# Transformer layer with two gated attention branches and two gated FFNs

A Trainium2 kernel in Tile, and a series of changes to it. Each change is traced through the code, then its result is given.

The kernel runs a gated FFN, a mixer with two attention branches, an output projection, a second gated FFN and a final norm on 1024 rows of 1024 features. FFN and mixer input products use a seven-product block scheme whose operands are split into high and low float32r parts by `split` and multiplied by `mm3` into PSUM, and intermediate rows travel through DRAM tiles. In the attention phase `run` advances generator jobs in a software pipeline: a job computes scores and softmax when it starts, transposes its probabilities two steps later, multiplies them by the values three steps later, and in branch B normalises and transposes the result into `y` around the fourth step. Within a step the newest job is advanced first. Buffers are tagged tiles with a fixed number of slots per tag; the recorded reads and writes of each tile give the semaphores that order the engines and decide when a slot is released.

## The inputs

The reference program's inputs, by name, type and shape:

~~~text
x: float32 [1, 1024, 1024]
ffn1_norm: float32 [1, 1024]
ffn1_w_in: float32 [1, 1024, 5632]
ffn1_w_out: float32 [1, 2816, 1024]
mix_norm: float32 [1, 1024]
w_mix_in: float32 [1, 1024, 5120]
b_gate: float32 [1, 2048]
rel_bias_a: float32 [1, 8, 257]
lambda_q1: float32 [1, 64]
lambda_k1: float32 [1, 64]
lambda_q2: float32 [1, 64]
lambda_k2: float32 [1, 64]
subln_g: float32 [1, 128]
t5_bias: float32 [4, 32]
w_branch_a: float32 [1, 512, 1024]
w_branch_b: float32 [1, 512, 1024]
w_o: float32 [1, 1024, 1024]
ffn2_norm: float32 [1, 1024]
ffn2_w_in: float32 [1, 1024, 5632]
ffn2_w_out: float32 [1, 2816, 1024]
final_norm: float32 [1024]
~~~

## The kernel

This version passes the check below.

~~~python
import math
from contextlib import ExitStack
import concourse.bass as bass
import concourse.tile as tile
from concourse import mybir
from concourse.masks import make_identity
from concourse._compat import with_exitstack
F32 = mybir.dt.float32
F32R = mybir.dt.float32r
AF = mybir.ActivationFunctionType
ALU = mybir.AluOpType
PSUM = bass.MemoryType.PSUM
DRAM = bass.MemoryType.DRAM
P = 128
S = 1024
D = 1024
NT = S // P
KT = D // P
HALF = 512
FF = 2816
NF = FF // P
NK = NF // 2
A_HEADS, A_DIM = 8, 64
B_HEADS, B_DIM = 4, 64
REL_CLIP = 128
EPS = 1e-6
BIG = 1e30
LAMBDA_INIT = 0.8 - 0.6 * math.exp(0.0)
QA, KA, VA, QB, KB, VB, GATE = 0, 512, 1024, 1536, 2048, 2560, 3072
T5_RUNS = [
    (-1023, -91, 15), (-90, -64, 14), (-63, -46, 13), (-45, -32, 12),
    (-31, -23, 11), (-22, -16, 10), (-15, -12, 9), (-11, -8, 8),
    (-7, -7, 7), (-6, -6, 6), (-5, -5, 5), (-4, -4, 4), (-3, -3, 3),
    (-2, -2, 2), (-1, -1, 1), (0, 0, 0), (1, 1, 17), (2, 2, 18), (3, 3, 19),
    (4, 4, 20), (5, 5, 21), (6, 6, 22), (7, 7, 23), (8, 11, 24),
    (12, 15, 25), (16, 22, 26), (23, 31, 27), (32, 45, 28), (46, 128, 29),
]
RAW, WU, TF, TT = 10, 10, 10, 3
WA = 640
EA = 768
WB = 1024
HEADS = 5
SKEW = 32
EB = 1152
@with_exitstack
def hybrid_layer_kernel(ctx, tc, x, ffn1_norm, ffn1_w_in, ffn1_w_out, mix_norm, w_mix_in,
                        b_gate, rel_bias_a, lambda_q1, lambda_k1, lambda_q2, lambda_k2,
                        subln_g, t5_bias, w_branch_a, w_branch_b, w_o, ffn2_norm,
                        ffn2_w_in, ffn2_w_out, final_norm, out):
    nc = tc.nc
    x, out = x[0], out[0]
    w_mix = w_mix_in[0]
    const = ctx.enter_context(tc.tile_pool(name="const", bufs=1))
    small = ctx.enter_context(tc.tile_pool(name="small", bufs=4))
    sb = ctx.enter_context(tc.tile_pool(name="sb", bufs=1))
    dram = ctx.enter_context(tc.tile_pool(name="dram", bufs=1, space=DRAM))
    def big(shape, name, dtype=F32R):
        return sb.tile(shape, dtype, tag="big", bufs=14, name=name)
    def raw_tile(shape, name="raw", dtype=F32):
        return sb.tile(shape, dtype, tag="raw", bufs=RAW, name=name)
    def unit(shape, name="unit"):
        return sb.tile(shape, F32R, tag="w", bufs=WU, name=name)
    def temp(shape, name="temp"):
        return sb.tile(shape, F32, tag="f", bufs=TF, name=name)
    def wtemp(shape, name, dtype=F32):
        return sb.tile(shape, dtype, tag="t", bufs=TT, name=name)
    def branch_unit(shape, name):
        return wtemp(shape, name, F32R)
    ident = const.tile([P, P], F32, name="ident")
    make_identity(nc, ident)
    junk = const.tile([P, D], mybir.dt.bfloat16, name="junk")
    neg_half = const.tile([P, 1], F32, name="neg_half")
    nc.vector.memset(neg_half, -0.5)
    def split(src, hi, lo, scale=None, on_pool=False):
        if scale is None:
            nc.scalar.copy(out=hi, in_=src)
        else:
            nc.scalar.activation(out=hi, in_=src, func=AF.Copy, scale=scale)
        h = hi.bitcast(F32)
        if scale is None:
            (nc.gpsimd if on_pool else nc.vector).tensor_tensor(out=lo, in0=src, in1=h, op=ALU.subtract)
        else:
            nc.vector.scalar_tensor_tensor(out=lo, in0=src, scalar=scale, in1=h,
                                           op0=ALU.mult, op1=ALU.subtract)
    def split_units(src, make=unit, on_pool=False):
        hi, lo = (make(list(src.shape), n) for n in ("whi", "wlo"))
        split(src, hi, lo, on_pool=on_pool)
        return hi, lo
    def add(out_, a, b, op=ALU.add):
        nc.vector.tensor_tensor(out=out_, in0=a, in1=b, op=op)
    def w_cols(w, c0, n, k0=0, nk=KT):
        return w.rearrange("(k p) f -> p k f", p=P)[:, k0:k0 + nk, c0:c0 + n]
    def load(src, tile_):
        nc.sync.dma_start(out=tile_, in_=src)
        return tile_
    def move(eng, dst, src):
        eng.dma_start(out=dst.bitcast(F32), in_=src.bitcast(F32))
    def mm3(ps, a, b, first, last, shared=False):
        nc.tensor.matmul(ps, a[0], b[0], start=first, stop=False, skip_group_check=shared)
        nc.tensor.matmul(ps, a[0], b[1], start=False, stop=False, skip_group_check=shared)
        nc.tensor.matmul(ps, a[1], b[0], start=False, stop=last, skip_group_check=shared)
    def load_gain(g, eng=nc.gpsimd):
        t = sb.tile([P, D], F32, tag="gain", bufs=1, name="gain")
        eng.dma_start(out=t, in_=g.partition_broadcast(P))
        return t
    def rsqrt(v, tag="r", bufs=4):
        r = small.tile([P, 1], F32, tag=tag, bufs=bufs, name="r")
        nc.gpsimd.tensor_tensor(out=r, in0=v, in1=neg_half, op=ALU.pow)
        return r
    def halves(xt):
        return [xt[:, :HALF], xt[:, HALF:]]
    def store_rows(dst, xt):
        for d in range(2):
            nc.sync.dma_start(out=dst[:, d * HALF:(d + 1) * HALF], in_=xt[d])
    PRODUCTS = (("A11", "B11", "q"), ("S1", "T1", "r"), ("A12", "B21", "s"), ("S2", "T2", "q"),
                ("S4", "B22", "r"), ("S3", "T3", "q"), ("A22", "N4", "q"))
    U_OPS = ("A11", "A12", "S1", "S2", "S3", "S4", "A22")
    def new_u(names):
        return {n: tuple(big([P, 4, HALF], f"{n}{c}") for c in "hl") for n in names}
    class Row:
        def __init__(self, x):
            self.x, self.ssq = x, small.tile([P, 2], F32, tag="rsq", bufs=10, name="rsq")
        def take(self, d=None):
            c = slice(0, D) if d is None else slice(d * HALF, (d + 1) * HALF)
            nc.scalar.activation(out=junk[:, :c.stop - c.start], in_=self.x[:, c], func=AF.Square, scale=D ** -0.5,
                                 accum_out=self.ssq[:, d or 0:(d or 0) + 1])
        def scale(self, gain):
            v = small.tile([P, 1], F32, tag="v", name="v")
            nc.vector.tensor_scalar(out=v, in0=self.ssq[:, 0:1], scalar1=EPS, scalar2=None, op0=ALU.add)
            nc.vector.scalar_tensor_tensor(out=self.x, in0=self.x, scalar=rsqrt(v), in1=gain,
                                           op0=ALU.mult, op1=ALU.mult)
        def take_right(self, gain):
            self.take(1)
            r = self.x[:, HALF:]
            add(r, r, gain[:, HALF:], ALU.mult)
        def scale_halves(self, gain):
            v = small.tile([P, 1], F32, tag="v", name="v")
            nc.vector.scalar_tensor_tensor(out=v, in0=self.ssq[:, 0:1], scalar=EPS, in1=self.ssq[:, 1:2],
                                           op0=ALU.add, op1=ALU.add)
            r = rsqrt(v)
            left, right = halves(self.x)
            nc.scalar.activation(out=right, in_=right, func=AF.Copy, scale=r)
            nc.vector.scalar_tensor_tensor(out=left, in0=left, scalar=r, in1=gain[:, :HALF],
                                           op0=ALU.mult, op1=ALU.mult)
    def put(u, name, t, rows, ps):
        tr = ps.tile([P, 4, P], F32, tag="tr", bufs=2, name="tr")
        for k in range(4):
            nc.tensor.transpose(tr[:, k, :], rows[:, k * P:(k + 1) * P], ident)
        split(tr, *(v[:, :, t * P:(t + 1) * P] for v in u[name]))
    def norm0(t, row0, u, ps):
        for d, name in enumerate(("A11", "A12")):
            put(u, name, t, halves(row0.x)[d], ps)
    def norm1a(t, row0, row1, u, ps):
        (a11, a12), (a21, a22) = halves(row0.x), halves(row1.x)
        s1 = temp([P, HALF], "s1")
        add(s1, a21, a22)
        add(a21, a11, a21, ALU.subtract)
        put(u, "S1", t, s1, ps)
        add(a11, s1, a11, ALU.subtract)
        add(a12, a12, a11, ALU.subtract)
        put(u, "S2", t, a11, ps)
        put(u, "S4", t, a12, ps)
    def norm1b(t, row1, u, ps):
        put(u, "S3", t, halves(row1.x)[0], ps)
        put(u, "A22", t, halves(row1.x)[1], ps)
    def weight_ops(blocks, shape):
        t = {}
        def diff(name, a, b):
            t[name] = wtemp(shape, name)
            add(t[name], a, b, ALU.subtract)
            return t[name]
        def get(name):
            if name == "T1":
                diff("T1", blocks["B12"], blocks["B11"])
            elif name == "T2":
                diff("T2", blocks["B22"], t["T1"])
            elif name == "T3":
                diff("T3", blocks["B22"], blocks["B12"])
            elif name == "N4":
                diff("N4", blocks["B21"], t["T2"])
            return split_units(t[name] if name in t else blocks[name])
        return get
    class Combine:
        def __init__(self, ps, shape, sink):
            self.ps, self.shape, self.sink, self.held, self.chains = ps, shape, sink, {}, {}
            self.spill = False
        def acc(self, m):
            name = "p" if self.spill and m == 0 else PRODUCTS[m][2]
            first = name not in self.chains
            if first:
                n = math.prod(self.shape[1:])
                full = self.ps.tile([P, HALF], F32, tag="mm", bufs=6, name="prod")[:, :n]
                self.chains[name] = (full if len(self.shape) == 2 else
                                     full.rearrange("p (a b) -> p a b", a=self.shape[1]))
            return self.chains[name], first
        def after(self, m, p):
            def hold(name):
                self.held[name] = temp(self.shape, name)
                nc.scalar.copy(out=self.held[name], in_=p)
            def give(name, th, blk):
                h = self.held[name]
                add(h, p, h)
                self.sink(th, blk, h)
            if self.spill and m == 0:
                hold("p1")
            elif self.spill and m < 4:
                name, args = (None, ("c22",), ("c11", 0, 0), ("c12",))[m][0], ((0, 0) if m == 2 else None)
                self.held[name] = temp(self.shape, name)
                add(self.held[name], p, self.held["p1"])
                if args:
                    self.sink(*args, self.held[name])
            elif self.spill and m == 6:
                give("p1", 1, 0)
            elif m in (0, 1, 3):
                hold(("c11", "c22", None, "c12")[m])
            elif m == 2:
                give("c11", 0, 0)
            elif m < 6:
                give(*(("c12", 0, 1), ("c22", 1, 1))[m - 4])
            else:
                self.sink(1, 0, p)
    later = []
    def flush():
        while later:
            later.pop()()
    class Pair:
        def __init__(self, w, c1, c2, u, ps, sink, spill=False):
            self.w, self.c, self.u = w, (c1, c2), u
            self.sums = Combine(ps, [P, HALF], sink)
            self.todo = list(range(len(PRODUCTS)))
            self.spill = spill
            self.sums.spill = spill
        def product(self, m, get):
            an, bn, _ = PRODUCTS[m]
            w = get(bn)
            acc, first = self.sums.acc(m)
            for k in range(4):
                mm3(acc, [v[:, k, :] for v in w], [v[:, k, :] for v in self.u[an]],
                    first and k == 0, k == 3, not first)
            self.sums.after(m, acc)
        def load(self, n):
            return load(w_cols(self.w, self.c[n], P), raw_tile([P, KT, P]))
        def head(self):
            r1 = self.load(0)
            get = weight_ops({"B11": r1[:, :4], "B21": r1[:, 4:]}, [P, 4, P])
            for m in (0, 2):
                self.product(m, get)
                self.todo.remove(m)
        def rest(self):
            r1, r2 = (self.load(n) for n in range(2))
            get = weight_ops({"B11": r1[:, :4], "B21": r1[:, 4:], "B12": r2[:, :4], "B22": r2[:, 4:]},
                             [P, 4, P])
            for n, m in enumerate(self.todo[:-1]):
                self.product(m, get)
                if n == 0:
                    flush()
            later.append(lambda: self.product(self.todo[-1], get))
    def run_all(gen):
        for _ in gen:
            pass
    def ffn_in(w_in, u, ps, extra=None):
        silu, hid = [], {}
        def put(name, i, src):
            nc.sync.dma_start(out=h_ops[name][i], in_=src)
        def hidden(j, th):
            i, odd = j // 2, j % 2
            if (th, odd) != (1, 0):
                put(("A11", "A22" if th else "A12")[odd], i, hid[j, th])
            if not (odd and th):
                return
            a11, a21, a12, a22 = (hid.pop(k) for k in ((j - 1, 0), (j - 1, 1), (j, 0), (j, 1)))
            s1, s2 = temp([P, HALF], "hs1"), temp([P, HALF], "hs2")
            add(s1, a21, a22)
            put("S1", i, s1)
            add(a21, a11, a21, ALU.subtract)
            put("S3", i, a21)
            add(s2, s1, a11, ALU.subtract)
            put("S2", i, s2)
            add(a12, a12, s2, ALU.subtract)
            put("S4", i, a12)
        begun = drams(HEADS, [P, HALF], "gb")
        keeps = []
        def make_sink(j):
            keep = {}
            keeps.append(keep)
            def sink(th, blk, ap):
                if blk == 0:
                    dst = temp([P, HALF], "gate") if th else ap
                    silu.append(nc.scalar.activation(out=dst, in_=ap, func=AF.Silu))
                    ap = dst
                if j < HEADS and (th, blk) == (0, 0):
                    nc.sync.dma_start(out=begun[j], in_=ap)
                    return
                keep[th, blk] = ap
                if (th, 0) in keep and (th, 1) in keep:
                    hid[j, th] = h = keep[th, 1]
                    nc.vector.tensor_tensor(out=h, in0=h, in1=keep[th, 0], op=ALU.mult)
                    hidden(j, th)
            return sink
        pairs = [Pair(w_in, j * P, FF + j * P, u, ps, make_sink(j)) for j in range(NF)]
        for p in pairs[:HEADS]:
            p.head()
            yield
        for j, p in enumerate(pairs):
            if j < HEADS:
                keeps[j][0, 0] = load(begun[j], temp([P, HALF], "gb"))
            if extra and j in (5, 8, 11, 14):
                with tc.issue_after(silu[-1].ins):
                    next(extra, None)
            p.rest()
    OUT = {"P1": ("A11", "B11", "q", 0, 0), "P2": ("A12", "B21", "s", 0, 0), "P3": ("S4", "B22", "r", 0, 1),
           "P4": ("A22", "N4", "q", 1, 0), "P5": ("S1", "T1", "r", 1, 1), "P6": ("S2", "T2", "q", 0, 1),
           "P7": ("S3", "T3", "q", 1, 1),
           "W00": ("M0", "B1", "q0", 0, 0), "W01": ("M0", "B2", "q1", 0, 1), "W11": ("M1", "B2", "q2", 1, 1),
           "W10": ("M1", "B1", "q3", 1, 0)}
    FFN_ORDER = ("P1", "P5", "P6", "P3", "P7", "P2", "P4")
    WO_ORDER = ("W00", "W01", "W11", "W10")
    FFN_LOADS = {(0, 0): (("B11", 0, 8),), (0, 1): (("B11", 8, 11), ("B12", 0, 4)),
                 (0, 3): (("B12", 4, 8),), (0, 7): (("B12", 8, 11),),
                 (1, 0): (("B22", 0, 4),), (1, 4): (("B22", 4, 8),), (1, 8): (("B22", 8, 11),),
                 (3, 0): (("B21", 0, 4),), (3, 4): (("B21", 4, 8),), (3, 8): (("B21", 8, 11),)}
    WO_LOADS = {(0, 0): (("B1", 0, 8),), (0, 4): (("B2", 0, 8),)}
    def out_projection(w_out, operand, order, loads, scale, x_src, x_dst, ps,
                       early, mid, late, last=False):
        plain = order == WO_ORDER
        wv = w_out.rearrange("(i two p) d -> two p i d", two=1 if plain else 2, p=P)
        nk = wv.shape[2]
        blocks, banks, begun, complete = {}, {}, set(), set()
        steps = []
        rows, whole = [[[None, None] for _ in range(4)] for _ in range(2)], [None] * 4
        def load_block(name, i0, i1):
            n = 2 if name == "B11" else 4
            for j0 in range(i0, i1, n):
                r = min(n, i1 - j0)
                b = raw_tile([P, 2, HALF], name) if n == 2 else big([P, 4, HALF], name, F32)
                dh = int(name[-1]) - 1
                nc.sync.dma_start(out=b[:, :r], in_=wv[0 if plain else int(name[1]) - 1][
                    :, j0:j0 + r, dh * HALF:(dh + 1) * HALF])
                for i in range(r):
                    blocks[name, j0 + i] = b[:, i, :]
        def weight(name, i):
            if plain:
                return blocks[name, i]
            b11, b12, b21, b22 = (blocks.get((n, i)) for n in ("B11", "B12", "B21", "B22"))
            if name in ("T1", "T2"):
                add(b11, b12 if name == "T1" else b22, b11, ALU.subtract)
            elif name == "T3":
                add(b12, b22, b12, ALU.subtract)
            return {"B11": b11, "T1": b11, "T2": b11, "B21": b21, "N4": b21, "B22": b22, "T3": b12}[name]
        def prepare(th, dh):
            for t in range(4):
                if th:
                    whole[t] = whole[t] or raw_tile([P, D], "xc")
                    rows[1][t] = halves(whole[t])
                elif t % 2 == 0 and rows[0][t][1 - dh] is None:
                    xu = big([P, 2, 2, HALF], "x", F32)
                    for n in range(4):
                        rows[0][t + n // 2][n % 2] = xu[:, n // 2, n % 2, :]
                load(x_src[4 * th + t][:, dh * HALF:(dh + 1) * HALF], rows[th][t][dh])
        for m, name in enumerate(order):
            an, bn, chain, th, dh = OUT[name]
            first = chain not in banks
            c = slice(dh * HALF, (dh + 1) * HALF)
            if first:
                banks[chain] = [ps.tile([P, HALF], F32, tag=tag, bufs=n, name="po") for tag, n in
                                (("mm", 6), ("mm", 6)) + ((("mm", 6),) * 2 if chain[0] == "q" else (("tr", 2),) * 2)]
            if m == len(order) - 1 and last:
                early()
            for i in range(nk):
                for args in loads.get((m, i), ()):
                    load_block(*args)
                steps.append((split_units(operand(an, i)), split_units(weight(bn, i))))
                if bn == "B21":
                    add(blocks[bn, i], blocks[bn, i], blocks["B11", i], ALU.subtract)
                if m == len(order) - 1 and i == nk - 2:
                    continue
                for t in range(4):
                    for n, (a, w) in enumerate(steps):
                        mm3(banks[chain][t], [v[:, t * P:(t + 1) * P] for v in a], w,
                            first and i == 0, i == nk - 1 and n == len(steps) - 1, not first)
                steps.clear()
                if m == 0 and i == 0:
                    flush()
                if i == (nk - 1) // 2 and (th, dh) not in begun:
                    begun.add((th, dh))
                    prepare(th, dh)
            done = (th, dh) not in [OUT[o][3:] for o in order[m + 1:]]
            for t in range(4):
                xt = rows[th][t][dh]
                nc.vector.scalar_tensor_tensor(out=xt, in0=banks[chain][t], scalar=scale, in1=xt,
                                               op0=ALU.mult, op1=ALU.add)
                if done and not th:
                    nc.sync.dma_start(out=x_dst[t][:, c], in_=xt)
            if done:
                complete.add((th, dh))
                if th:
                    (mid if dh else late)(whole)
                elif (0, 1 - dh) in complete and not last:
                    early()
    def drams(n, shape, name, dtype=F32):
        return [dram.tile(shape, dtype, name=f"{name}{i}") for i in range(n)]
    def stored(name, i, c=slice(0, HALF)):
        if name != "A11":
            return load(h_ops[name][i][:, c], temp([P, c.stop - c.start], "ha"))
        if i % 4 == 0:
            stored.tile = big([P, 4, HALF], "ha", F32)
        return load(h_ops[name][i], stored.tile[:, i % 4, :])
    def renorm(x_dst, gain, u, ps, projection, extra_heads=0):
        row0, row1 = [], []
        def early():
            u.update(new_u(("A11", "A12")))
            for t in range(4):
                row0.append(Row(load(x_dst[t], raw_tile([P, D], "xt"))))
            for t in range(4):
                row0[t].take()
                row0[t].scale(gain)
                norm0(t, row0[t], u, ps)
        def mid(rows):
            for t in range(4):
                row1.append(Row(rows[t]))
                nc.sync.dma_start(out=x_dst[4 + t][:, HALF:], in_=rows[t][:, HALF:])
                row1[t].take_right(gain)
        def late(rows):
            u.update(new_u(("S1", "S2", "S4")))
            for t in range(4):
                nc.sync.dma_start(out=x_dst[4 + t][:, :HALF], in_=rows[t][:, :HALF])
                row1[t].take(0)
                row1[t].scale_halves(gain)
                for _ in range(1 + extra_heads * (t == 0)):
                    next(projection, None)
                norm1a(t, row0[t], row1[t], u, ps)
            next(projection, None)
            u.update(new_u(("S3", "A22")))
            for t in range(4):
                norm1b(t, row1[t], u, ps)
        return early, mid, late
    h_ops = {n: drams(NK, [P, HALF], f"h{n}") for n in U_OPS}
    x_part = drams(NT, [P, D], "xp")
    x_mid = drams(NT, [P, D], "xm")
    x_mix = drams(NT, [P, D], "xx")
    q_d = drams(8, [P, 2, S], "q", F32R)
    k_d = drams(8, [P, 2, S], "k", F32R)
    kx_d = drams(8, [P, 2, S], "kx", F32R)
    va_d = dram.tile([S, 2 * HALF], F32R, name="va")
    vb_d = dram.tile([S, HALF], F32, name="vb")
    g_d = drams(2 * KT, [P, S], "g")
    ta_d = drams(KT, [P, S], "ta")
    diag_a = dram.tile([A_HEADS, SKEW, EA], F32, name="diag_a")
    diag_b = dram.tile([B_HEADS, SKEW, EB], F32, name="diag_b")
    rows = lambda a: [a[t * P:(t + 1) * P, :] for t in range(NT)]
    gsub = const.tile([P, 1], F32, name="gsub")
    bg = const.tile([P, 16], F32, name="bg")
    neg_lam = const.tile([P, 1], F32, name="neg_lam")
    lams = []
    def setup(ps):
        def stage(shape, name):
            return sb.tile(shape, F32, tag="gain", bufs=1, name=name)
        def negate(dst, src):
            nc.gpsimd.tensor_scalar(out=dst, in0=src, scalar1=-1.0, scalar2=None, op0=ALU.mult)
        for q, k in ((lambda_q1, lambda_k1), (lambda_q2, lambda_k2)):
            qk = []
            for v in (q, k):
                vt = small.tile([P, B_DIM], F32, tag="lv", bufs=2, name="lv")
                nc.gpsimd.dma_start(out=vt, in_=v[0].partition_broadcast(P))
                qk.append(vt)
            dot = small.tile([P, 1], F32, tag="dot", name="dot")
            nc.vector.tensor_tensor_reduce(out=qk[0], in0=qk[0], in1=qk[1], scale=1.0, scalar=0.0,
                                           op0=ALU.mult, op1=ALU.add, accum_out=dot)
            lams.append(dot)
        nc.gpsimd.dma_start(out=gsub, in_=subln_g[0].rearrange("(p o) -> p o", o=1))
        nc.gpsimd.tensor_scalar(out=gsub, in0=gsub, scalar1=1.0 - LAMBDA_INIT, scalar2=None, op0=ALU.mult)
        bg_rows = stage([16, P], "bg_rows")
        nc.gpsimd.dma_start(out=bg_rows, in_=b_gate[0].rearrange("(j p) -> j p", p=P))
        trb = ps.tile([P, 4, P], F32, tag="tr", bufs=2, name="trb")
        nc.tensor.transpose(trb[:, 0, :16], bg_rows, ident[:16, :16])
        nc.vector.tensor_copy(out=bg, in_=trb[:, 0, :16])
        def spread(src, heads, n):
            return bass.AP(src.tensor, src.offset, [[n, heads], [0, P // heads], [1, n]])
        def write_rows(diag, heads, length, src, e0, e1):
            r = P // heads
            for c in range(SKEW // r):
                nc.gpsimd.dma_start(out=diag[:, c * r:(c + 1) * r, e0:e1], in_=src)
        yield
        ea = stage([P, EA], "ea")
        n_clip = EA - (2 * REL_CLIP + 1)
        nc.gpsimd.dma_start(out=ea[:, n_clip:], in_=spread(rel_bias_a[0], A_HEADS, 2 * REL_CLIP + 1))
        negate(ea[:, n_clip:], ea[:, n_clip:])
        nc.gpsimd.tensor_copy(out=ea[:, :n_clip], in_=ea[:, n_clip:n_clip + 1].to_broadcast([P, n_clip]))
        write_rows(diag_a, A_HEADS, EA, ea, 0, EA)
        yield
        tb = small.tile([P, 32], F32, tag="tb", bufs=1, name="tb")
        nc.gpsimd.dma_start(out=tb, in_=spread(t5_bias, B_HEADS, 32))
        for e0, e1 in ((0, EB - HALF), (EB - HALF, EB)):
            eb = stage([P, EB - HALF], "eb")
            for lo, hi, b in T5_RUNS:
                i0, i1 = max(lo + 1023, e0), min(hi + 1024, e1)
                if i0 < i1:
                    negate(eb[:, i0 - e0:i1 - e0], tb[:, b:b + 1].to_broadcast([P, i1 - i0]))
            write_rows(diag_b, B_HEADS, EB, eb[:, :e1 - e0], e0, e1)
            yield
    with tc.tile_pool(name="ps1", bufs=1, space=PSUM) as ps:
        u = new_u(U_OPS)
        gain = load_gain(ffn1_norm[0], nc.scalar)
        ffn1 = ffn_in(ffn1_w_in[0], u, ps, setup(ps))
        row0, row1 = [], []
        for t in range(4):
            row0.append(Row(load(rows(x)[t], raw_tile([P, D], "xt"))))
            row0[t].take()
            row0[t].scale(gain)
            norm0(t, row0[t], u, ps)
        for t in range(4):
            next(ffn1, None)
            row1.append(Row(load(rows(x)[4 + t], raw_tile([P, D], "xt"))))
            row1[t].take()
            row1[t].scale(gain)
            norm1a(t, row0[t], row1[t], u, ps)
        next(ffn1, None)
        for t in range(4):
            norm1b(t, row1[t], u, ps)
        run_all(ffn1)
        u2 = {}
        def project_v(br, c0):
            rw = [load(w_cols(w_mix, c0, HALF, 2 * r, 2), raw_tile([P, 2, HALF])) for r in range(4)]
            gets = [weight_ops({"B11": rw[q][:, :, :256], "B12": rw[q][:, :, 256:],
                                "B21": rw[2 + q][:, :, :256], "B22": rw[2 + q][:, :, 256:]},
                               [P, 2, 256]) for q in range(2)]
            def make_sink(a):
                def sink(th, blk, ap):
                    t0 = 4 * th + 2 * a
                    if br == 1:
                        if (th, blk) == (1, 0):
                            o = temp([P, 2, 256], "vo")
                            nc.scalar.copy(out=o, in_=ap)
                            ap = o
                        nc.sync.dma_start(out=vb_d[t0 * P:(t0 + 2) * P, blk * 256:(blk + 1) * 256].rearrange(
                            "(s p) c -> p s c", p=P), in_=ap)
                        return
                    for s in range(2):
                        o = sb.tile([P, HALF], F32R, tag="f", bufs=TF, name="vo")
                        hi = bass.AP(o.tensor, o.offset, [o.ap[0], [256, 2], [192, 2], [1, 64]])
                        lo = bass.AP(o.tensor, o[:, 64:65].offset, [o.ap[0], [256, 2], [64, 2], [1, 64]])
                        src = ap[:, s, :].rearrange("p (a b d) -> p a b d", a=2, b=2)
                        split(src, hi, lo)
                        move(nc.sync, va_d[(t0 + s) * P:(t0 + s + 1) * P, blk * HALF:(blk + 1) * HALF], o)
                return sink
            ch = [Combine(ps, [P, 2, 256], make_sink(a)) for a in range(2)]
            for ms in ((0, 1), (2, 3), (4, 5), (6,)):
                ops = {}
                for a in range(2):
                    for m in ms:
                        an, bn, _ = PRODUCTS[m]
                        if a == 0:
                            ops[m] = [g(bn) for g in gets]
                        acc, first = ch[a].acc(m)
                        for s in range(2):
                            c = slice((2 * a + s) * P, (2 * a + s + 1) * P)
                            for k in range(4):
                                mm3(acc[:, s, :], [v[:, k, c] for v in u2[an]],
                                    [v[:, k % 2, :] for v in ops[m][k // 2]],
                                    first and s == 0 and k == 0, k == 3, not (first and s == 0))
                        ch[a].after(m, acc)
        def qk_sink(n):
            def sink(th, blk, ap):
                hi = sb.tile([P, HALF], F32R, tag="f", bufs=TF, name="qkh")
                own = (th, blk) != (1, 0)
                lo = ap if own else temp([P, HALF], "qkl")
                split(ap, hi, lo, scale=-0.125 if blk == 0 else None)
                lo = lo.bitcast(F32R)
                for c, v in enumerate((hi, lo)):
                    for d, dst in enumerate((k_d, kx_d) if blk else (q_d,)):
                        move(nc.sync, dst[n][:, c ^ d, th * HALF:(th + 1) * HALF], v)
            return sink
        def gate_sink(j):
            def sink(th, blk, ap):
                dst = ap if (th, blk) != (1, 0) else temp([P, HALF], "sig")
                nc.scalar.activation(out=dst, in_=ap, func=AF.Sigmoid, bias=bg[:, KT * blk + j:KT * blk + j + 1])
                nc.sync.dma_start(out=g_d[KT * blk + j][:, th * HALF:(th + 1) * HALF], in_=dst)
            return sink
        def mixer_in():
            pairs = []
            for n in range(8):
                q0, k0 = (QA, KA) if n < 4 else (QB, KB)
                pairs.append(Pair(w_mix, q0 + (n % 4) * P, k0 + (n % 4) * P, u2, ps, qk_sink(n)))
            pairs += [Pair(w_mix, GATE + j * P, GATE + D + j * P, u2, ps, gate_sink(j), j < 2) for j in range(KT)]
            for p in pairs[8:15]:
                p.head()
                yield
            for n, p in enumerate(pairs[10:15] + pairs[8:10] + pairs[:8] + pairs[15:]):
                p.rest()
                if n in (10, 11):
                    flush()
                    project_v(n - 10, (VA, VB)[n - 10])
        gain = load_gain(mix_norm[0])
        mix = mixer_in()
        out_projection(ffn1_w_out[0], stored, FFN_ORDER, FFN_LOADS, 0.5, rows(x), x_mid, ps,
                       *renorm(x_mid, gain, u2, ps, mix, 2))
        run_all(mix)
        flush()
    ys = []
    with tc.tile_pool(name="ps2", bufs=1, space=PSUM) as ps:
        e1, e2 = (small.tile([P, 1], F32, tag="le", bufs=2, name="le") for _ in range(2))
        nc.scalar.activation(out=e1, in_=lams[0], func=AF.Exp)
        nc.scalar.activation(out=e2, in_=lams[1], func=AF.Exp)
        nc.vector.tensor_tensor(out=e2, in0=e2, in1=e1, op=ALU.subtract)
        nc.vector.tensor_scalar(out=neg_lam, in0=e2, scalar1=-LAMBDA_INIT, scalar2=None, op0=ALU.add)
        def load_qkv(n, parts=1):
            qs, ks, kl = (big([P, 2, S], name) for name in ("qs", "ks", "kl"))
            for p in range(parts):
                c = slice(p * S // parts, (p + 1) * S // parts)
                for dst, src in ((qs, q_d[n]), (ks, k_d[n]), (kl, kx_d[n])):
                    move(nc.sync, dst[:, :, c],
                         bass.AP(src.tensor, src.offset + c.start, [[S, P], [P * S, 2], [1, S // parts]]))
            return qs, ks, kl
        def load_v(src, n, dtype):
            vt = big([P, NT, 256], "vt", dtype)
            move(nc.sync, vt, src.rearrange("(t p) c -> p t c", p=P)[:, :, n * 256:(n + 1) * 256])
            return vt
        def scores(qkv, h, i, k0, w):
            qs, ks, kl = qkv
            n = 1 if w <= HALF else 2
            wc = w // n
            sc = ps.tile([P, 2, HALF], F32, tag="sc", bufs=2, name="sc")
            c = slice(i * P, (i + 1) * P)
            for m in range(n):
                kc = slice(k0 + m * wc, k0 + (m + 1) * wc)
                nc.tensor.matmul(sc[:, m, :wc], qs[:, h, c], ks[:, h, kc], start=True, stop=False)
                nc.tensor.matmul(sc[:, m, :wc], qs[:, h, c], kl[:, h, kc], start=False, stop=True)
            return sc[:, :n, :wc], n
        def softmax(sc, n, nb, dst, rs):
            mn = small.tile([P, 1], F32, tag="mn", name="mn")
            d3 = dst.rearrange("p (n w) -> p n w", n=n)
            nc.vector.tensor_tensor_reduce(out=d3, in0=sc, in1=nb.rearrange("p (n w) -> p n w", n=n),
                                           scale=1.0, scalar=3e38, op0=ALU.add, op1=ALU.min, accum_out=mn)
            nc.scalar.activation(out=dst, in_=dst, func=AF.Exp, bias=mn, scale=-1.0, accum_out=rs)
        def transpose_p(blocks, whole=False):
            pt = ps.tile([P, 4, P], F32, tag="pt", bufs=2, name="pt")
            for b, p in enumerate(blocks):
                nc.tensor.transpose(pt[:, b, :], p, ident)
            src = pt[:, :len(blocks), :].rearrange("p b q -> p (b q)")
            if not whole:
                return split_units(src)
            dst = sb.tile(list(src.shape), F32, tag="w", bufs=WU, name="pT")
            nc.scalar.copy(out=dst, in_=src)
            return dst
        def bias_rows(dst, diag, h, length, w):
            nc.gpsimd.memset(dst[:64, w - 64:], BIG)
            if diag is diag_a:
                nc.gpsimd.memset(dst[64:, :64], BIG)
            for p in range(0, P, SKEW):
                c0, c1 = (0, w - 64) if p < 64 else (64 if diag is diag_a else 0, w)
                nc.sync.dma_start(out=dst[p:p + SKEW, c0:c1],
                                  in_=bass.AP(diag.tensor, diag.offset + h * SKEW * length + P - 1 - p + c0,
                                              [[length - 1, SKEW], [1, c1 - c0]]))
        def run(jobs, filler=None):
            live = []
            for step, job in enumerate(list(jobs) + [None] * 4):
                for g in [job] + live[::-1] if job else live[::-1]:
                    next(g, None)
                live = (live + [job] if job else live)[-4:]
        def jobs_a(pr):
            ctx_ = {}
            def job(sb_, h):
                if not ctx_:
                    ctx_["qkv"] = load_qkv(pr)
                    ctx_["vt"] = load_v(va_d, pr, F32R)
                    ctx_["y"] = big([P, 2, S], "y")
                    ys.append(ctx_["y"])
                    ctx_["nb"] = big([P, 2, S], "nb", F32)
                    for hh in range(2):
                        bias_rows(ctx_["nb"][:, hh, :WA], diag_a, 2 * pr + hh, EA, WA)
                qkv, vt, y, nb = (ctx_[n] for n in ("qkv", "vt", "y", "nb"))
                i0, i1 = 2 * sb_, 2 * sb_ + 1
                first = [max(0, i - 4) for i in (i0, i1)]
                slots = [(kb, s) for kb in range(first[1], i0 + 1) for s in range(2)]
                if first[0] < first[1]:
                    slots.append((first[0], 0))
                slots.append((i1, 1))
                pms = []
                for s, i in enumerate((i0, i1)):
                    w = (i - first[s] + 1) * P
                    sc, n = scores(qkv, h, i, first[s] * P, w)
                    pm = raw_tile([P, D], "pm")[:, :w]
                    rs = small.tile([P, 1], F32, tag="rs", name="rs")
                    softmax(sc, n, nb[:, h, WA - w:WA], pm, rs)
                    ri = small.tile([P, 1], F32, tag="ri", name="ri")
                    nc.vector.reciprocal(out=ri, in_=rs)
                    nc.gpsimd.tensor_tensor(out=pm, in0=pm, in1=ri.to_broadcast([P, w]), op=ALU.mult)
                    pms.append(pm)
                yield
                yield
                pts = []
                for u0 in range(0, len(slots), 4):
                    pts.append(transpose_p([pms[s][:, (kb - first[s]) * P:(kb - first[s] + 1) * P]
                                            for kb, s in slots[u0:u0 + 4]]))
                yield
                pv = ps.tile([P, 256], F32, tag="pv", bufs=2, name="pv")
                b = 0
                while b < len(slots):
                    kb, s = slots[b]
                    nq = 2 if b + 1 < len(slots) and slots[b + 1][0] == kb else 1
                    o = (b % 4) * P
                    for c in range(2):
                        nc.tensor.matmul(pv[:, s * P:(s + nq) * P], vt[:, kb, 128 * h:128 * h + 128],
                                         pts[b // 4][c][:, o:o + nq * P], start=(b == 0 and c == 0),
                                         stop=(b + nq == len(slots) and c == 1))
                    b += nq
                if h == 0:
                    ctx_["ysum"] = temp([P, 256], "ysum")
                ysum = ctx_["ysum"]
                rh, rl = slice(64 * h, 64 * h + 64), slice(64 - 64 * h, 128 - 64 * h)
                nc.scalar.copy(out=ysum[rh, :], in_=pv[rl, :])
                nc.vector.tensor_tensor(out=ysum[rh, :], in0=pv[rh, :], in1=ysum[rh, :], op=ALU.add)
                if h == 1:
                    c = slice(sb_ * 256, (sb_ + 1) * 256)
                    split(ysum, y[:, 0, c], y[:, 1, c], on_pool=True)
            return [job(sb_, h) for sb_ in range(4) for h in range(2)]
        def branch_a():
            for jj in range(KT // 2):
                wr = load(w_cols(w_branch_a[0], jj * 256, 256, 0, 4), sb.tile([P, 4, 256], F32, tag="gain", bufs=1, name="wa"))
                for j in (2 * jj, 2 * jj + 1):
                    w = split_units(wr[:, :, (j % 2) * P:(j % 2 + 1) * P], branch_unit)
                    for n in range(2):
                        c = slice(n * HALF, (n + 1) * HALF)
                        gl = load(g_d[j][:, c], temp([P, HALF], "gl"))
                        pb = ps.tile([P, HALF], F32, tag="pv", bufs=2, name="pb")
                        for k in range(4):
                            mm3(pb, [v[:, k, :] for v in w], [ys[k][:, v, c] for v in range(2)], k == 0, k == 3)
                        nc.vector.tensor_tensor(out=gl, in0=pb, in1=gl, op=ALU.mult)
                        nc.sync.dma_start(out=ta_d[j][:, c], in_=gl)
                        yield
        def jobs_b(hb, filler):
            ctx_ = {}
            def job(i):
                if not ctx_:
                    ctx_["qkv"] = load_qkv(4 + hb)
                    ctx_["y"] = big([P, 2, S], "y")
                    ys.append(ctx_["y"])
                    if hb % 2 == 0:
                        nbs.append((big([P, 2, S], "nb", F32), load_v(vb_d, hb // 2, F32)))
                        for hh in range(2):
                            bias_rows(nbs[-1][0][:, hh, :], diag_b, hb + hh, EB, WB)
                    ctx_["nb"] = nbs[-1][0][:, hb % 2, :]
                    ctx_["vt"] = nbs[-1][1][:, :, (hb % 2) * P:(hb % 2 + 1) * P]
                qkv, vt, y, nb = (ctx_[n] for n in ("qkv", "vt", "y", "nb"))
                w = (i + 1) * P
                pr, rs = [], []
                for r in range(2):
                    sc, n = scores(qkv, r, i, 0, w)
                    pm = raw_tile([P, WB], "pm")[:, :w]
                    s_ = small.tile([P, 1], F32, tag="rs", name="rs")
                    softmax(sc, n, nb[:, WB - w:], pm, s_)
                    pr.append(pm)
                    rs.append(s_)
                r1, r2 = (small.tile([P, 1], F32, tag="ri", name="ri") for _ in range(2))
                nc.vector.reciprocal(out=r1, in_=rs[0])
                nc.vector.reciprocal(out=r2, in_=rs[1])
                nc.vector.scalar_tensor_tensor(out=r2, in0=r2, scalar=neg_lam, in1=rs[0],
                                               op0=ALU.mult, op1=ALU.mult)
                nc.vector.scalar_tensor_tensor(out=pr[0], in0=pr[1], scalar=r2, in1=pr[0],
                                               op0=ALU.mult, op1=ALU.add)
                yield
                yield
                pts = []
                for b0 in range(0, i + 1, 4):
                    pts.append(transpose_p([pr[0][:, b * P:(b + 1) * P] for b in range(b0, min(b0 + 4, i + 1))], True))
                due[0] += 0.5
                while due[0] >= 1:
                    due[0] -= 1
                    next(filler, None)
                yield
                pv = ps.tile([P, P], F32, tag="pv", bufs=2, name="pv")
                for kb in range(i + 1):
                    nc.tensor.matmul(pv, pts[kb // 4][:, (kb % 4) * P:(kb % 4 + 1) * P], vt[:, kb, :],
                                     start=kb == 0, stop=kb == i)
                o1 = temp([P, P], "o1")
                nc.scalar.activation(out=o1, in_=pv, func=AF.Copy, scale=r1)
                sq = temp([P, P], "sq")
                v = small.tile([P, 1], F32, tag="v", name="v")
                nc.vector.tensor_tensor_reduce(out=sq, in0=o1, in1=o1, scale=1.0 / P, scalar=EPS,
                                               op0=ALU.mult, op1=ALU.add, accum_out=v)
                dg = small.tile([P, P], F32, tag="dg", bufs=2, name="dg")
                nc.gpsimd.tensor_tensor(out=dg, in0=ident, in1=rsqrt(v).to_broadcast([P, P]), op=ALU.mult)
                yield
                tr = ps.tile([P, 4, P], F32, tag="pt", bufs=2, name="try")
                nc.tensor.matmul(tr[:, 0, :], o1, dg, start=True, stop=True)
                c = slice(i * P, (i + 1) * P)
                split(tr[:, 0, :], y[:, 0, c], y[:, 1, c], scale=gsub)
            return [job(i) for i in range(NT)]
        jobs, nbs = [], []
        for pr in range(4):
            jobs += jobs_a(pr)
        filler = branch_a()
        due = [0]
        for hb in range(4):
            jobs += jobs_b(hb, filler)
        run(jobs)
        for _ in filler:
            pass
    with tc.tile_pool(name="ps3", bufs=1, space=PSUM) as ps:
        mo = {(th, g): big([P, 4, HALF], f"m{th}{g}", F32) for g in range(2) for th in range(2)}
        for jj in range(KT // 2):
            wr = load(w_cols(w_branch_b[0], jj * 256, 256, 0, 4), raw_tile([P, 4, 256]))
            for odd in range(2):
                j = 2 * jj + odd
                w = split_units(wr[:, :, odd * P:(odd + 1) * P], branch_unit)
                for th in range(2):
                    c = slice(th * HALF, (th + 1) * HALF)
                    gl = load(g_d[KT + j][:, c], temp([P, HALF], "gl"))
                    ta = load(ta_d[j][:, c], temp([P, HALF], "tA"))
                    pb = ps.tile([P, HALF], F32, tag="mm", bufs=6, name="pb")
                    for k in range(4):
                        mm3(pb, [v[:, k, :] for v in w], [ys[4 + k][:, v, c] for v in range(2)], k == 0, k == 3)
                    nc.vector.tensor_tensor(out=gl, in0=pb, in1=gl, op=ALU.mult)
                    add(mo[th, j // 4][:, j % 4, :], gl, ta)
        gain = load_gain(ffn2_norm[0])
        u3 = {}
        ffn2 = ffn_in(ffn2_w_in[0], u3, ps)
        out_projection(w_o[0], lambda n, i: mo[int(n[1]), i // 4][:, i % 4, :], WO_ORDER, WO_LOADS, 1.0, x_mid, x_mix, ps,
                       *renorm(x_mix, gain, u3, ps, ffn2))
        run_all(ffn2)
        gain_f = load_gain(final_norm)
        def finish2(t, row):
            nc.sync.dma_start(out=out[t * P:(t + 1) * P, :], in_=row.x)
        row1 = []
        def early2():
            for t in range(4):
                row = Row(load(x_part[t], raw_tile([P, D], "xt")))
                row.take()
                row.scale(gain_f)
                finish2(t, row)
        def mid2(rows):
            for t in range(4):
                row1.append(Row(rows[t]))
                row1[t].take_right(gain_f)
        def late2(rows):
            for t in range(4):
                row1[t].take(0)
                row1[t].scale_halves(gain_f)
                finish2(4 + t, row1[t])
        out_projection(ffn2_w_out[0], stored, FFN_ORDER, FFN_LOADS, 0.5, x_mix, x_part, ps,
                       early2, mid2, late2, True)
_INS = ['x', 'ffn1_norm', 'ffn1_w_in', 'ffn1_w_out', 'mix_norm', 'w_mix_in', 'b_gate', 'rel_bias_a',
        'lambda_q1', 'lambda_k1', 'lambda_q2', 'lambda_k2', 'subln_g', 't5_bias', 'w_branch_a',
        'w_branch_b', 'w_o', 'ffn2_norm', 'ffn2_w_in', 'ffn2_w_out', 'final_norm']
_OUTS = [((1, S, D), 'float32')]
def kernel(**inputs):
    import numpy as _np
    import concourse.bacc as _bacc
    import concourse.tile as _tile
    from concourse import mybir as _mybir
    from concourse.bass_utils import run_bass_kernel_spmd as _run
    nc = _bacc.Bacc("TRN2", target_bir_lowering=False, num_devices=1)
    arrays, args = {}, []
    for name in _INS:
        a = _np.ascontiguousarray(inputs[name])
        arrays[f"in_{name}_dram"] = a
        args.append(nc.dram_tensor(f"in_{name}_dram", a.shape, _mybir.dt.from_np(a.dtype), kind="ExternalInput").ap())
    for i, (shape, dtype) in enumerate(_OUTS):
        dt = _mybir.dt.from_np(_np.dtype(dtype))
        args.append(nc.dram_tensor(f"out_{i}_dram", shape, dt, kind="ExternalOutput").ap())
    with _tile.TileContext(nc, schedule_with_timeline_sim=True) as tc:
        hybrid_layer_kernel(tc, *args)
    r = _run(nc, [arrays], core_ids=[0])
    got = tuple(r.results[0][f"out_{i}_dram"] for i in range(len(_OUTS)))
    return got[0]
~~~

## The check

Each version is built for the chip and then run in the instruction-level simulator with its race detector on. The run must end, and the outputs must be finite and agree with the reference within bounds. A version can fail by a data race (a PSUM bank conflict among them), a semaphore race, a deadlock, NaN or inf, wrong values, a read of memory that it has not written, or a refusal by the build. The simulator fills memory that was never written with NaN and refuses most reads of bytes that still belong to an earlier tile. Tile gives a tile its slot at its first write; tiles of one tag take their slots in the order in which the code first writes them, while other ready work may be reordered; a deadlock over slots is found when the kernel is built.

## Change 1, to the kernel above

~~~diff
--- before.py
+++ after.py
@@ -743,18 +743,16 @@
                     ctx_["vt"] = nbs[-1][1][:, :, (hb % 2) * P:(hb % 2 + 1) * P]
                 qkv, vt, y, nb = (ctx_[n] for n in ("qkv", "vt", "y", "nb"))
                 w = (i + 1) * P
-                pr, rs = [], []
+                pr, rs = [], small.tile([P, 2], F32, tag="rs2", name="rs2")
                 for r in range(2):
                     sc, n = scores(qkv, r, i, 0, w)
                     pm = raw_tile([P, WB], "pm")[:, :w]
-                    s_ = small.tile([P, 1], F32, tag="rs", name="rs")
-                    softmax(sc, n, nb[:, WB - w:], pm, s_)
+                    softmax(sc, n, nb[:, WB - w:], pm, rs[:, r:r + 1])
                     pr.append(pm)
-                    rs.append(s_)
-                r1, r2 = (small.tile([P, 1], F32, tag="ri", name="ri") for _ in range(2))
-                nc.vector.reciprocal(out=r1, in_=rs[0])
-                nc.vector.reciprocal(out=r2, in_=rs[1])
-                nc.vector.scalar_tensor_tensor(out=r2, in0=r2, scalar=neg_lam, in1=rs[0],
+                ri = small.tile([P, 2], F32, tag="ri2", name="ri2")
+                r1, r2 = ri[:, 0:1], ri[:, 1:2]
+                nc.vector.reciprocal(out=ri, in_=rs)
+                nc.vector.scalar_tensor_tensor(out=r2, in0=r2, scalar=neg_lam, in1=rs[:, 0:1],
                                                op0=ALU.mult, op1=ALU.mult)
                 nc.vector.scalar_tensor_tensor(out=pr[0], in0=pr[1], scalar=r2, in1=pr[0],
                                                op0=ALU.mult, op1=ALU.add)
@@ -772,19 +770,28 @@
                 for kb in range(i + 1):
                     nc.tensor.matmul(pv, pts[kb // 4][:, (kb % 4) * P:(kb % 4 + 1) * P], vt[:, kb, :],
                                      start=kb == 0, stop=kb == i)
-                o1 = temp([P, P], "o1")
-                nc.scalar.activation(out=o1, in_=pv, func=AF.Copy, scale=r1)
-                sq = temp([P, P], "sq")
-                v = small.tile([P, 1], F32, tag="v", name="v")
-                nc.vector.tensor_tensor_reduce(out=sq, in0=o1, in1=o1, scale=1.0 / P, scalar=EPS,
-                                               op0=ALU.mult, op1=ALU.add, accum_out=v)
-                dg = small.tile([P, P], F32, tag="dg", bufs=2, name="dg")
-                nc.gpsimd.tensor_tensor(out=dg, in0=ident, in1=rsqrt(v).to_broadcast([P, P]), op=ALU.mult)
+                if i % 2 == 0:
+                    ctx_["o"] = temp([P, 2, P], "o"), small.tile([P, 2], F32, tag="v2", bufs=2, name="v2")
+                o, v = ctx_["o"]
+                nc.scalar.activation(out=o[:, i % 2, :], in_=pv, func=AF.Copy, scale=r1)
+                sq = small.tile([P, P], F32, tag="sq", bufs=1, name="sq")
+                nc.vector.tensor_tensor_reduce(out=sq, in0=o[:, i % 2, :], in1=o[:, i % 2, :], scale=1.0 / P,
+                                               scalar=EPS, op0=ALU.mult, op1=ALU.add,
+                                               accum_out=v[:, i % 2:i % 2 + 1])
+                if i % 2 == 0:
+                    return
+                r = small.tile([P, 2], F32, tag="r2", bufs=2, name="r2")
+                nc.gpsimd.tensor_tensor(out=r, in0=v, in1=neg_half.to_broadcast([P, 2]), op=ALU.pow)
+                dg = temp([P, 2, P], "dg")
+                for n in range(2):
+                    nc.gpsimd.tensor_tensor(out=dg[:, n, :], in0=ident, in1=r[:, n:n + 1].to_broadcast([P, P]),
+                                            op=ALU.mult)
                 yield
                 tr = ps.tile([P, 4, P], F32, tag="pt", bufs=2, name="try")
-                nc.tensor.matmul(tr[:, 0, :], o1, dg, start=True, stop=True)
-                c = slice(i * P, (i + 1) * P)
-                split(tr[:, 0, :], y[:, 0, c], y[:, 1, c], scale=gsub)
+                for n in range(2):
+                    nc.tensor.matmul(tr[:, n, :], o[:, n, :], dg[:, n, :], start=True, stop=True)
+                c = slice((i - 1) * P, (i + 1) * P)
+                split(tr[:, :2, :].rearrange("p b q -> p (b q)"), y[:, 0, c], y[:, 1, c], scale=gsub)
             return [job(i) for i in range(NT)]
         jobs, nbs = [], []
         for pr in range(4):
~~~

In jobs_b, the two row sums and reciprocals become columns of [P, 2] tiles, and normalisation, transpose and split run once per pair of query blocks. Two things are to be checked: whether r1, a column of ri, keeps its value through the r2 update until the scaled copy of pv, and whether o and v2 hold both blocks' data when the odd block reads them.

`nc.vector.reciprocal(out=ri, in_=rs)` fills both columns of ri after the two softmax calls have written `rs[:, r:r + 1]`. The r2 update writes only `ri[:, 1:2]`, so `ri[:, 0:1]` stays 1/rs for the first softmax. Block n takes its ri slot before block n-3 reaches the scaling of pv, so blocks n-3 to n hold four tiles, and tag "ri2" has four slots. Tag "rs2" is released within the softmax stage.

The even block writes `o[:, 0, :]` and column 0 of v and returns; one step later the odd block writes the other halves, and only then does `ALU.pow` read all of v. Each block holds o and v as locals, so the next pair's new `ctx_["o"]` does not replace them. The next o uses another of ten "f" slots and the next v the second "v2" slot.

Both matmuls into `tr` carry `start=True` in one bank. The Trainium skill's PSUM page says that this clears written-bits and not data, so `tr[:, 0, :]` survives until `split` reads both halves.

Verdict: it passes the check.

Result: the version passed the check.

## Change 2, on top of change 1

~~~diff
--- before.py
+++ after.py
@@ -782,7 +782,7 @@
                     return
                 r = small.tile([P, 2], F32, tag="r2", bufs=2, name="r2")
                 nc.gpsimd.tensor_tensor(out=r, in0=v, in1=neg_half.to_broadcast([P, 2]), op=ALU.pow)
-                dg = temp([P, 2, P], "dg")
+                dg = small.tile([P, 2, P], F32, tag="dg", bufs=2, name="dg")
                 for n in range(2):
                     nc.gpsimd.tensor_tensor(out=dg[:, n, :], in0=ident, in1=r[:, n:n + 1].to_broadcast([P, P]),
                                             op=ALU.mult)
~~~

The paired dg tile moves from the shared "f" tag to its own "dg" tag in the small pool, with two buffers. Two things are to be checked: whether two [P, 2, P] dg buffers fit in SBUF beside all other pools, and whether two dg slots are released by the matmuls into tr in time for the following pairs.

Pool "sb" takes, per partition, 14 "big" slots of 8 KiB, 10 "raw" of 4, 10 "w" of 2, 10 "f" of 2, 3 "t" of 2 and one "gain" of 4, which is 202 KiB. Moving dg out of "f" saves nothing, since `TF` stays 10 and [P, HALF] tiles set the size.

Pool "const" holds 2720 bytes: 512 for ident, 2048 for junk, 64 for bg and three tiles padded to 32. Pool "small" in the version it starts from holds 2688 bytes with the same padding, with 512 for "lv", 512 for "sq" and 320 for "rsq" as its largest parts. Two dg buffers of 1024 bytes raise it to 4736. The Trainium skill's SBUF page leaves about 208 KiB usable; 7456 bytes are 7.28 KiB, so under 201 KiB remain for a pool of 202.

The two slots alone would turn over: a dg is read by the matmuls into `tr` one step after it is written, and the next pair's dg comes two steps after it. The layout of the pools fails regardless.

Verdict: the build refuses it.

Result: the version was refused by the build.

~~~text
ValueError: Not enough space for pool "sb" with 202 kb per partition, max_allocated=0 in MemoryType.SB. There was 200.5625 kb per partition left
  Pool allocated at kernel.py:55
  line 869, in kernel: hybrid_layer_kernel(tc, *args)
~~~

## Change 3, on top of change 1

~~~diff
--- before.py
+++ after.py
@@ -743,17 +743,17 @@
                     ctx_["vt"] = nbs[-1][1][:, :, (hb % 2) * P:(hb % 2 + 1) * P]
                 qkv, vt, y, nb = (ctx_[n] for n in ("qkv", "vt", "y", "nb"))
                 w = (i + 1) * P
-                pr, rs = [], small.tile([P, 2], F32, tag="rs2", name="rs2")
+                pr, rs = [], []
                 for r in range(2):
                     sc, n = scores(qkv, r, i, 0, w)
                     pm = raw_tile([P, WB], "pm")[:, :w]
-                    softmax(sc, n, nb[:, WB - w:], pm, rs[:, r:r + 1])
+                    s_ = small.tile([P, 1], F32, tag="rs", name="rs")
+                    softmax(sc, n, nb[:, WB - w:], pm, s_)
                     pr.append(pm)
-                ri = small.tile([P, 2], F32, tag="ri2", name="ri2")
-                r1, r2 = ri[:, 0:1], ri[:, 1:2]
-                nc.vector.reciprocal(out=ri, in_=rs)
-                nc.vector.scalar_tensor_tensor(out=r2, in0=r2, scalar=neg_lam, in1=rs[:, 0:1],
-                                               op0=ALU.mult, op1=ALU.mult)
+                    rs.append(s_)
+                r1, r2 = (small.tile([P, 1], F32, tag="ri", name="ri") for _ in range(2))
+                nc.vector.scalar_tensor_tensor(out=r2, in0=rs[0], scalar=neg_lam, in1=rs[1],
+                                               op0=ALU.mult, op1=ALU.divide)
                 nc.vector.scalar_tensor_tensor(out=pr[0], in0=pr[1], scalar=r2, in1=pr[0],
                                                op0=ALU.mult, op1=ALU.add)
                 yield
@@ -773,6 +773,7 @@
                 if i % 2 == 0:
                     ctx_["o"] = temp([P, 2, P], "o"), small.tile([P, 2], F32, tag="v2", bufs=2, name="v2")
                 o, v = ctx_["o"]
+                nc.vector.reciprocal(out=r1, in_=rs[0])
                 nc.scalar.activation(out=o[:, i % 2, :], in_=pv, func=AF.Copy, scale=r1)
                 sq = small.tile([P, P], F32, tag="sq", bufs=1, name="sq")
                 nc.vector.tensor_tensor_reduce(out=sq, in0=o[:, i % 2, :], in1=o[:, i % 2, :], scale=1.0 / P,
~~~

In jobs_b, row sums and reciprocals return to [P, 1] tiles, r2 is computed with a divide, and the reciprocal for r1 moves to just before pv is scaled. Two things are to be checked: whether the four rs slots suffice with rs[0] held until that reciprocal, and whether r1's first write can follow later blocks' r2 writes in tag ri without a circular wait.

Each branch B block writes two tiles of tag "rs", which has four slots. rs[1] is last read by the r2 update, but rs[0] is now also read by `nc.vector.reciprocal(out=r1, in_=rs[0])`, three steps later. `run` starts block 3 before block 0 reaches that line. When block 3 has its rs[0], blocks 0, 1, 2 and 3 hold all four slots, and the Exp activation that writes block 3's rs[1] needs a fifth.

In tag "ri" the first write of r1 is now that late reciprocal, while r2 is first written in the softmax stage. In code order block 3's r2 precedes block 0's r1, and the tag is granted in that order.

The circle closes. Block 3's rs[1] waits for block 0's rs[0] to be released; the release waits for the reciprocal into block 0's r1; that r1 waits for block 3's r2 to be written first; and that r2 reads block 3's rs[1]. No reordering breaks it. `ALU.divide` as op1 is a second fault, but instructions are encoded only after scheduling, which does not finish.

Verdict: it deadlocks.

Result: the version deadlocked.

~~~text
DeadlockException: Deadlock detected!
Tile wa_11902 (needed by I-11903, InstDMACopy from kernel.py::94) is waiting for a slot of tag 'gain' of pool 'sb' (bufs=1); all of that tag's slots are held by wa_11450.
Tile wlo_11672 (needed by I-11674, InstTensorTensor from kernel.py::81) is waiting for a slot of tag 't' of pool 'sb' (bufs=3); all of that tag's slots are held by whi_11452, whi_11671, wlo_11453.
Tile rs_11437 (needed by I-11440, InstActivation from kernel.py::634) is waiting for a slot of tag 'rs' (without tag= or offset=, a tile's tag is its name) of pool 'small' (bufs=4); all of that tag's slots are held by rs_11265, rs_11327, rs_11388, rs_11429.
Tile pb_11556 (needed by I-11557, InstMatmult from kernel.py::99) is waiting for a slot of tag 'pv' of pool 'ps2' (bufs=2); all of that tag's slots are held by pv_11473, pv_11511.
[cut]
~~~

## Change 4, on top of change 1

~~~diff
--- before.py
+++ after.py
@@ -743,16 +743,18 @@
                     ctx_["vt"] = nbs[-1][1][:, :, (hb % 2) * P:(hb % 2 + 1) * P]
                 qkv, vt, y, nb = (ctx_[n] for n in ("qkv", "vt", "y", "nb"))
                 w = (i + 1) * P
-                pr, rs = [], small.tile([P, 2], F32, tag="rs2", name="rs2")
+                pr, rs = [], []
                 for r in range(2):
                     sc, n = scores(qkv, r, i, 0, w)
                     pm = raw_tile([P, WB], "pm")[:, :w]
-                    softmax(sc, n, nb[:, WB - w:], pm, rs[:, r:r + 1])
+                    s_ = small.tile([P, 1], F32, tag="rs", name="rs")
+                    softmax(sc, n, nb[:, WB - w:], pm, s_)
                     pr.append(pm)
-                ri = small.tile([P, 2], F32, tag="ri2", name="ri2")
-                r1, r2 = ri[:, 0:1], ri[:, 1:2]
-                nc.vector.reciprocal(out=ri, in_=rs)
-                nc.vector.scalar_tensor_tensor(out=r2, in0=r2, scalar=neg_lam, in1=rs[:, 0:1],
+                    rs.append(s_)
+                r1, r2 = (small.tile([P, 1], F32, tag="ri", name="ri") for _ in range(2))
+                nc.vector.reciprocal(out=r1, in_=rs[0])
+                nc.vector.reciprocal(out=r2, in_=rs[1])
+                nc.vector.scalar_tensor_tensor(out=r2, in0=r2, scalar=neg_lam, in1=rs[0],
                                                op0=ALU.mult, op1=ALU.mult)
                 nc.vector.scalar_tensor_tensor(out=pr[0], in0=pr[1], scalar=r2, in1=pr[0],
                                                op0=ALU.mult, op1=ALU.add)
@@ -773,6 +775,7 @@
                 if i % 2 == 0:
                     ctx_["o"] = temp([P, 2, P], "o"), small.tile([P, 2], F32, tag="v2", bufs=2, name="v2")
                 o, v = ctx_["o"]
+                nc.vector.reciprocal(out=r1, in_=rs[0])
                 nc.scalar.activation(out=o[:, i % 2, :], in_=pv, func=AF.Copy, scale=r1)
                 sq = small.tile([P, P], F32, tag="sq", bufs=1, name="sq")
                 nc.vector.tensor_tensor_reduce(out=sq, in0=o[:, i % 2, :], in1=o[:, i % 2, :], scale=1.0 / P,
~~~

In jobs_b, row sums and reciprocals return to separate [P, 1] tiles, and r1 is computed a second time just before pv is scaled. Two things are to be checked: whether rs[0], held until the second reciprocal, leaves enough rs slots for later blocks to proceed, and whether r1 keeps its ri slot from its first write to the scaling of pv without a circular wait.

rs[0] is read again three steps after its softmax, so when block n starts, blocks n-3, n-2 and n-1 hold one of the four "rs" slots each. Block n's rs[0] is the fourth, and its rs[1] needs a fifth. Block n-3's late reciprocal reads its rs[0] and writes its r1, and that r1 has owned a slot since the early reciprocal. Nothing of block n stands before it, so it is ready work that may be scheduled earlier, and it frees the slot.

In tag "ri", also four slots, three older r1 tiles and block n's r1 leave none for block n's r2. Block n-3's r1 is released by the scaling of its pv. That needs its own `pts`, `vt`, a "pv" slot and o from ten "f" slots, all fed by code that uses nothing from block n. It too can go ahead, so no circle forms.

Between the two reciprocals nothing writes rs[0] or r1, since the r2 update writes another tile. The second one stores the same 1/rs[0] that the activation then reads as `scale=r1`.

Verdict: it passes the check.

Result: the version passed the check.

## Change 5, on top of change 4

~~~diff
--- before.py
+++ after.py
@@ -752,10 +752,8 @@
                     pr.append(pm)
                     rs.append(s_)
                 r1, r2 = (small.tile([P, 1], F32, tag="ri", name="ri") for _ in range(2))
-                nc.vector.reciprocal(out=r1, in_=rs[0])
-                nc.vector.reciprocal(out=r2, in_=rs[1])
-                nc.vector.scalar_tensor_tensor(out=r2, in0=r2, scalar=neg_lam, in1=rs[0],
-                                               op0=ALU.mult, op1=ALU.mult)
+                nc.vector.scalar_tensor_tensor(out=r2, in0=rs[0], scalar=neg_lam, in1=rs[1],
+                                               op0=ALU.mult, op1=ALU.divide)
                 nc.vector.scalar_tensor_tensor(out=pr[0], in0=pr[1], scalar=r2, in1=pr[0],
                                                op0=ALU.mult, op1=ALU.add)
                 yield
@@ -777,7 +775,7 @@
                 o, v = ctx_["o"]
                 nc.vector.reciprocal(out=r1, in_=rs[0])
                 nc.scalar.activation(out=o[:, i % 2, :], in_=pv, func=AF.Copy, scale=r1)
-                sq = small.tile([P, P], F32, tag="sq", bufs=1, name="sq")
+                sq = temp([P, P], "sq")
                 nc.vector.tensor_tensor_reduce(out=sq, in0=o[:, i % 2, :], in1=o[:, i % 2, :], scale=1.0 / P,
                                                scalar=EPS, op0=ALU.mult, op1=ALU.add,
                                                accum_out=v[:, i % 2:i % 2 + 1])
@@ -785,7 +783,7 @@
                     return
                 r = small.tile([P, 2], F32, tag="r2", bufs=2, name="r2")
                 nc.gpsimd.tensor_tensor(out=r, in0=v, in1=neg_half.to_broadcast([P, 2]), op=ALU.pow)
-                dg = temp([P, 2, P], "dg")
+                dg = small.tile([P, 2, P], F32, tag="dg", bufs=2, name="dg")
                 for n in range(2):
                     nc.gpsimd.tensor_tensor(out=dg[:, n, :], in0=ident, in1=r[:, n:n + 1].to_broadcast([P, P]),
                                             op=ALU.mult)
~~~

The early reciprocals give way to a divide for r2, leaving r1 only its late reciprocal; sq moves to the "f" tag and dg to the small pool. Two things are to be checked: whether the rs and ri slots can be granted in first-write order without a circular wait, and whether the two [P, 2, P] dg buffers fit in SBUF beside the other pools.

Tag "ri" now sees r1 first written by the late reciprocal, after the r2 of the block three later. Tag "rs" has four slots, and blocks 0 to 3 fill them with rs[0] before block 3's rs[1] is written. Block 0's rs[0] is freed only by the reciprocal into its r1, r1 must follow block 3's r2, and that r2 reads block 3's rs[1]: a circular wait. `ALU.divide` as op1 is a further fault, met at encoding.

The pools come first, since they are placed while the kernel function is traced, and slots are granted afterwards. With each tile padded to 32 bytes, "const" holds 2720 bytes per partition. In "small", sq is gone, and the tags besides dg total 1920 bytes; two dg buffers of 1024 make 3968. Together that is 6688 bytes, or 6.53 KiB.

Pool "sb" needs 112 + 40 + 20 + 20 + 6 + 4 = 202 KiB, and sq joining "f" leaves it so. SBUF's 224 KiB less 16 reserved is 208, and 208.53 are asked for. "sb" cannot be placed.

Verdict: the build refuses it.

Result: the version was refused by the build.

~~~text
ValueError: Not enough space for pool "sb" with 202 kb per partition, max_allocated=0 in MemoryType.SB. There was 201.3125 kb per partition left
  Pool allocated at kernel.py:55
  line 870, in kernel: hybrid_layer_kernel(tc, *args)
~~~
